# A change to a kernel

A Trainium2 kernel in Tile. Each change is traced through the code before it is run; then its result is given, and at the end why.

## The inputs

From the reference program:

~~~python
D_MODEL = 2048
BATCH = 1
SEQ = 256
DEPTH = 1
MEM_LEN = 256
BRANCH_W = D_MODEL // 2
N_BRANCH = 4
MOBA_HEADS = 8
MOBA_HEAD_DIM = BRANCH_W // MOBA_HEADS
MOBA_BLOCK = 256
MOBA_TOPK = 3
MOBA_Q_CHUNK = 16
CONV_WIDTH = 3
DSA_HEADS = 8
DSA_HEAD_DIM = BRANCH_W // DSA_HEADS
IDX_HEADS = 4
IDX_DIM = 64
DSA_TOPK_MAX = 256
DSA_Q_CHUNK = 64
MEM_HEADS = 4
MEM_HEAD_DIM = BRANCH_W // MEM_HEADS
EPS = 1e-6
SPLIT_SIZES = (BRANCH_W,) * 14 + (IDX_HEADS * IDX_DIM, IDX_DIM, IDX_HEADS) + (D_MODEL,) * N_BRANCH
IN_COLS = 14 * BRANCH_W + IDX_HEADS * IDX_DIM + IDX_DIM + IDX_HEADS + N_BRANCH * D_MODEL
kernel_name = 'hybrid_moba_conv_dsa_memory_gated'
_drawn_inputs = setup_inputs
def setup_inputs(seed: int = 0) -> dict:
    key = jax.random.key(seed)
    ks = jax.random.split(key, 11)
    f32 = jnp.float32
    x = jax.random.normal(ks[0], (BATCH, SEQ, D_MODEL), f32)
    mem = jax.random.normal(ks[1], (BATCH, MEM_LEN, D_MODEL), f32)
    ln_g = 1.0 + 0.02 * jax.random.normal(ks[2], (DEPTH, D_MODEL), f32)
    w_in = jax.random.normal(ks[3], (DEPTH, D_MODEL, IN_COLS), f32) * D_MODEL ** -0.5
    conv_w = jax.random.normal(ks[4], (DEPTH, CONV_WIDTH, BRANCH_W), f32) * CONV_WIDTH ** -0.5
    conv_b = 0.02 * jax.random.normal(ks[5], (DEPTH, BRANCH_W), f32)
    mem_ln_g = 1.0 + 0.02 * jax.random.normal(ks[6], (DEPTH, D_MODEL), f32)
    w_mem_kv = jax.random.normal(ks[7], (DEPTH, D_MODEL, 2 * BRANCH_W), f32) * D_MODEL ** -0.5
    w_branch = jax.random.normal(ks[8], (DEPTH, N_BRANCH, BRANCH_W, D_MODEL), f32) * BRANCH_W ** -0.5
    w_out = jax.random.normal(ks[9], (DEPTH, D_MODEL, D_MODEL), f32) * D_MODEL ** -0.5
    final_g = 1.0 + 0.02 * jax.random.normal(ks[10], (D_MODEL,), f32)
    return {'x': x, 'mem': mem, 'ln_g': ln_g, 'w_in': w_in, 'conv_w': conv_w, 'conv_b': conv_b,
            'mem_ln_g': mem_ln_g, 'w_mem_kv': w_mem_kv, 'w_branch': w_branch, 'w_out': w_out,
            'final_g': final_g}
def setup_inputs(seed=0):
    import zlib
    import numpy as np
    out = dict(_drawn_inputs(seed))
    spreads = {}
    factors = {'ln_g': 3.618, 'conv_b': 34.32, 'mem_ln_g': 24.45, 'final_g': 8.206}
    for name, (base, spread) in spreads.items():
        noise = np.random.default_rng([zlib.crc32(name.encode()), seed]).standard_normal(out[name].shape)
        drawn = base * np.exp(spread * noise) if base else spread * noise
        out[name] = __import__('jax').numpy.asarray(drawn.astype(out[name].dtype))
    for name, factor in factors.items():
        out[name] = (out[name] * factor).astype(out[name].dtype)
    return out
~~~

## The kernel

This version passes the check below. Lines that stand in the diff are not repeated here, as marked.

~~~python
import itertools
from contextlib import ExitStack
import concourse.bass as bass
import concourse.tile as tile
from concourse import mybir
from concourse.masks import make_identity
from concourse._compat import with_exitstack
F32 = mybir.dt.float32
F32R = mybir.dt.float32r
AF = mybir.ActivationFunctionType
ALU = mybir.AluOpType
AX = mybir.AxisListType
P = 128
T = 256
D = 2048
W = 1024
KC = D // P
NB = 512
EPS = 1e-6
NEG = -1e30
TAKEN = -3e38
TB = 256
A_Q, A_K, A_V, A_G = 0, W, 2 * W, 3 * W
C_B, C_C, C_H, C_G = 4 * W, 5 * W, 6 * W, 7 * W
S_Q, S_K, S_V, S_G = 8 * W, 9 * W, 10 * W, 11 * W
M_Q, M_G = 12 * W, 13 * W
# ... lines 27 to 54 stand in the diff
    g_m = const.tile([P, KC], F32, name="g_m")
    cw = const.tile([P, 3, 8], F32, name="cw")
    cb = const.tile([P, 8], F32, name="cb")
    nc.gpsimd.dma_start(out=g_x, in_=ln_g)
    nc.gpsimd.dma_start(out=g_m, in_=mem_ln_g)
    nc.gpsimd.dma_start(out=cw, in_=conv_w)
    nc.gpsimd.dma_start(out=cb, in_=conv_b)
    ident = const.tile([P, P], F32, name="ident")
    make_identity(nc, ident)
    warm = tmp.tile([P, 256], F32, name="sm", tag="sm")
    nc.vector.memset(warm, 0.0)
    table = const.tile([P, 2], F32, name="table")
    nc.vector.memset(table, 0.0)
    nc.scalar.activation(out=table[:, 0:1], in_=table[:, 0:1], func=AF.Copy, scale=table[:, 1:2])
    wp = bank("warm", "pp")
    for _ in range(5):
        nc.tensor.matmul(wp[:, 0:256], lhsT=warm[:, 128:256], rhs=warm, start=True, stop=True)
    mhalf = const.tile([P, 2], F32, name="mhalf")
    nc.gpsimd.memset(mhalf, -0.5)
    mask_a = const.tile([P, 384], F32, name="mask_a")
    nc.gpsimd.memset(mask_a, 0.0)
    nc.gpsimd.affine_select(out=mask_a[:, 0:128], in_=mask_a[:, 0:128], compare_op=ALU.is_ge,
                            fill=NEG, base=0, pattern=[[-1, 128]], channel_multiplier=1)
    nc.gpsimd.affine_select(out=mask_a[:, 128:384], in_=mask_a[:, 128:384], compare_op=ALU.is_ge,
                            fill=NEG, base=128, pattern=[[-1, 256]], channel_multiplier=1)
    def split(hi, lo, src):
        nc.scalar.copy(out=hi, in_=src)
# ... lines 82 to 88 stand in the diff
        c = src.shape[2]
        per, half = 4 * NB // w, 2 * NB // w
        for k0 in range(0, src.shape[1], per):
            raw = raw_tile(w)[:, :, :c]
            nc.sync.dma_start(out=raw, in_=src[:, k0:k0 + per])
            for h0 in range(0, per, half):
                hi, lo = parts_tiles(w, c)
                split(hi, lo, raw[:, h0:h0 + half])
                for k in range(half):
                    yield hi[:, k], lo[:, k], k0 + h0 + k
    def split_tokens(raw, k, g, dst):
        gs = g[:, k:k + 1]
        nc.scalar.activation(out=dst[:, 0], in_=raw, func=AF.Copy, scale=gs)
# ... lines 102 to 142 stand in the diff
        nc.scalar.activation(out=raw, in_=raw, func=AF.Square, accum_out=ss[:, t:t + 1])
    def inv_rms(ss, name):
        col = const.tile([P, 2], F32, name=name + "_col")
        nc.vector.tensor_scalar(ss, ss, 1.0 / D, EPS, op0=ALU.mult, op1=ALU.add)
        nc.gpsimd.tensor_tensor(out=col, in0=ss, in1=mhalf, op=ALU.pow)
        row = const.tile([P, T], F32, name=name + "_row")
        pr = bank("pr", "s")[:, :T]
        for t in range(2):
            nc.tensor.transpose(pr[:, t * P:(t + 1) * P], col[:, t:t + 1].to_broadcast([P, P]), ident)
        nc.vector.tensor_copy(out=row, in_=pr)
        return col, row
    def rows(r, n):
        return r.unsqueeze(1).to_broadcast([P, n, T])
# ... lines 156 to 194 stand in the diff
        return t
    def matmul3(o, a, b, start=True, stop=True, **kw):
        nc.tensor.matmul(o, lhsT=a[:, 0], rhs=b[:, 0], start=start, stop=False, **kw)
        nc.tensor.matmul(o, lhsT=a[:, 0], rhs=b[:, 1], start=False, stop=False, **kw)
# ... lines 199 to 206 stand in the diff
            s = bank("s", "s")[:, :384]
            nc.tensor.matmul(s[:, 0:128], lhsT=q[:, h, 0:128], rhs=k[:, h, 0:128], start=True, stop=True)
            matmul3(s[:, 128:384], in_parts(q[:, h, 128:256]), in_parts(k[:, h]))
            sm = tmp.tile([P, 384], F32, name="sm", tag="sm")
            nc.vector.scalar_tensor_tensor(out=sm, in0=s, scalar=scale, in1=mask, op0=ALU.mult, op1=ALU.add)
            st = tmp.tile([P, 3, 2], F32, name="st")
            pr = tmp.tile([P, 512], F32, name="pr")[:, :384]
            for t, cs in ((0, slice(0, 128)), (1, slice(128, 384))):
                nc.vector.tensor_reduce(out=st[:, 0, t:t + 1], in_=sm[:, cs], axis=AX.X, op=ALU.max, negate=True)
                nc.scalar.activation(out=pr[:, cs], in_=sm[:, cs], func=AF.Exp, bias=st[:, 0, t:t + 1],
                                     accum_out=st[:, 1, t:t + 1])
            nc.vector.reciprocal(st[:, 2], st[:, 1])
            for t, cs in ((0, slice(0, 128)), (1, slice(128, 384))):
                nc.vector.tensor_scalar(pr[:, cs], pr[:, cs], st[:, 2, t:t + 1], None, op0=ALU.mult)
            pp = bank("pp", "pp")[:, :384]
            for i in range(3):
                nc.tensor.transpose(pp[:, i * P:(i + 1) * P], pr[:, i * P:(i + 1) * P], ident)
            pt = pt_tile()
            split(pt[:, 0, 0:256], pt[:, 1, 0:256], pp[:, 0:256])
            last = pr[:, 256:384]
            nc.scalar.copy(out=last, in_=pp[:, 256:384])
            if h % 2 == 0:
                yp = halves(bank("yp", "yp"))
            hs = slice(h * P, (h + 1) * P)
            matmul3(yp[:, h % 2, :], in_parts(v[:, 0, hs]), pt[:, :, 0:256], stop=False, skip_group_check=True)
# ... lines 232 to 241 stand in the diff
            qk = [(in_parts(q[:, 2 * h + c]), in_parts(k[:, 2 * h + c])) for c in range(2)]
            for t in range(2):
                for c, (qc, kc) in enumerate(qk):
                    matmul3(s[:, t], qc[:, :, t * P:(t + 1) * P], kc, start=(c == 0), stop=(c == 1))
            st = tmp.tile([P, 3, 2], F32, name="st")
            nc.vector.tensor_reduce(out=st[:, 2], in_=s, axis=AX.X, op=ALU.max, negate=True)
            nc.vector.tensor_scalar(st[:, 0], st[:, 2], scale, None, op0=ALU.mult)
            pr = tmp.tile([P, 512], F32, name="pr").rearrange("p (t m) -> p t m", t=2)
            for t in range(2):
                nc.scalar.activation(out=pr[:, t], in_=s[:, t], func=AF.Exp, bias=st[:, 0, t:t + 1],
                                     scale=scale, accum_out=st[:, 1, t:t + 1])
            nc.vector.reciprocal(st[:, 2], st[:, 1])
            for t in range(2):
                nc.vector.tensor_scalar(pr[:, t], pr[:, t], st[:, 2, t:t + 1], None, op0=ALU.mult)
            pp = halves(bank("pp", "pp"))
            for t in range(2):
                for m in range(2):
                    nc.tensor.transpose(pp[:, m, t * P:(t + 1) * P], pr[:, t, m * P:(m + 1) * P], ident)
            pt = pt_tile().rearrange("p s (m t) -> p s m t", m=2)
            split(pt[:, 0], pt[:, 1], pp)
            yp = halves(bank("yp", "yp"))
            vm = [in_parts(v[:, m, h * 256:(h + 1) * 256]) for m in range(2)]
# ... lines 264 to 280 stand in the diff
        wp = bank("wp", "pp")
        for t in range(2):
            nc.tensor.transpose(wp[:, t * 68:(t + 1) * 68], ikw[:, t * P:(t + 1) * P], ident[0:68, 0:68])
        wi = const.tile([P, 2, 4], F32, name="wi")
        for t in range(2):
            nc.vector.tensor_scalar(wi[:, t], wp[:, t * 68 + 64:t * 68 + 68], 64 ** -0.5 * 4 ** -0.5, None,
                                    op0=ALU.mult)
        return iq, ikp, wi
    def indexer(iq, ikp, wi):
        mask = const.tile([P, 384], F32, name="mask_s")
        score = const.tile([P, 384], F32, name="score")
        m8 = const.tile([P, 8], F32, name="m8")
        for j in range(4):
            lg = bank("lg", "s")[:, :384]
            nc.tensor.matmul(lg[:, 0:128], lhsT=iq[:, j // 2, 0:128], rhs=ikp[:, j % 2, 0:128], start=True, stop=True)
            nc.tensor.matmul(lg[:, 128:384], lhsT=iq[:, j // 2, 128:256], rhs=ikp[:, j % 2], start=True, stop=True)
            rl = tmp.tile([P, 384], F32, name="sm", tag="sm")
            nc.scalar.activation(out=rl, in_=lg, func=AF.Relu)
            for t, cs in ((0, slice(0, 128)), (1, slice(128, 384))):
                w = wi[:, t, j:j + 1]
                if j == 0:
                    nc.vector.tensor_scalar(score[:, cs], rl[:, cs], w, 0.0, op0=ALU.mult, op1=ALU.add)
                else:
                    nc.vector.scalar_tensor_tensor(out=score[:, cs], in0=rl[:, cs], scalar=w, in1=score[:, cs],
                                                   op0=ALU.mult, op1=ALU.add)
        nc.vector.tensor_add(score, score, mask_a)
        for cs in (slice(0, 128), slice(128, 384)):
            for _ in range(TOPK // 8):
                nc.vector.max(out=m8, in_=score[:, cs])
                nc.vector.match_replace(out=score[:, cs], in_to_replace=m8, in_values=score[:, cs], imm_value=TAKEN)
        nc.vector.tensor_scalar(mask, score, -2e38, NEG, op0=ALU.is_gt, op1=ALU.mult)
# ... lines 312 to 344 stand in the diff
            n = 1 if k0 == 0 else 2
            for k in range(k0, k0 + 4, n):
                nc.sync.dma_start(out=xraw[:, k:k + n], in_=xT[:, k:k + n])
                for i in range(n):
                    nc.sync.dma_start(out=raw[:, k + i - k0], in_=src[:, k + i])
                for i in range(n):
# ... lines 351 to 366 stand in the diff
            raw = raw_tile(T)
            nc.sync.dma_start(out=raw, in_=memT[:, 8 * b:8 * b + 8])
            for k in range(8):
                split_tokens(raw[:, k], 8 * b + k, g_m, m_hl[b][:, k])
        else:
            square_sums(mem, b - 2, m_ss)
# ... lines 373 to 438 stand in the diff
            pp = halves(bank("pp", "s"))
            for i in range(2):
# ... lines 441 to 450 stand in the diff
    blocks = [(0, NB), (NB, NB), (2 * NB, NB), (3 * NB, 256), (3 * NB + 256, 256)]
    last = len(blocks) - 1
    ss = const.tile([P, 2, last + 1], F32, name="o_ss")
    pre = const.tile([P, 2], F32, name="o_pre")
    var = const.tile([P, 2], F32, name="o_var")
# ... lines 456 to 465 stand in the diff
            if n == last - 1:
                nc.vector.tensor_reduce(out=pre[:, t:t + 1], in_=ss[:, t, :last], axis=AX.X, op=ALU.add)
                nc.vector.tensor_scalar(pre[:, t:t + 1], pre[:, t:t + 1], 1.0 / D, EPS, op0=ALU.mult, op1=ALU.add)
            if n == last:
                nc.vector.tensor_scalar(var[:, t:t + 1], ss[:, t, n:], 1.0 / D, pre[:, t:t + 1], op0=ALU.mult,
                                        op1=ALU.add)
                nc.gpsimd.tensor_tensor(out=inv[:, t:t + 1], in0=var[:, t:t + 1], in1=mhalf[:, 0:1], op=ALU.pow)
                nc.vector.tensor_mul(o, o, fg[:, ns])
                for eng, cs in ((nc.vector, slice(0, 512)), (nc.scalar, slice(512, 1280)), (nc.vector, slice(1280, D))):
                    o = xr[t][:, cs]
                    if eng is nc.vector:
                        nc.vector.tensor_scalar(o, o, inv[:, t:t + 1], None, op0=ALU.mult)
                    else:
                        nc.scalar.activation(out=o, in_=o, func=AF.Copy, scale=inv[:, t:t + 1])
                    (nc.scalar if eng is nc.scalar else nc.sync).dma_start(out=out[t * P:(t + 1) * P, cs], in_=o)
def kernel(x, mem, ln_g, w_in, conv_w, conv_b, mem_ln_g, w_mem_kv, w_branch, w_out, final_g):
    import numpy as np
    import concourse.bacc as bacc
    from concourse.bass_utils import run_bass_kernel_spmd
    def columns(v):
        return v.reshape(-1, P).T
    def chunks(v):
        return v.reshape(-1, P, v.shape[1]).transpose(1, 0, 2)
    def blocks(v, c):
        return v.reshape(-1, P, v.shape[1] // c, c).transpose(2, 1, 0, 3)
    w, kv = w_in[0], w_mem_kv[0]
# ... lines 492 to 499 stand in the diff
        "w_branch": np.stack([blocks(v, NB) for v in w_branch[0]]), "w_out": blocks(w_out[0], NB),
        "final_g": final_g,
    }
    arrays = {f"in_{n}": np.ascontiguousarray(a) for n, a in arrays.items()}
    nc = bacc.Bacc("TRN2", target_bir_lowering=False, num_devices=1)
    args = [nc.dram_tensor(n, a.shape, mybir.dt.from_np(a.dtype), kind="ExternalInput").ap()
            for n, a in arrays.items()]
    args.append(nc.dram_tensor("out_0", (T, D), F32, kind="ExternalOutput").ap())
    with tile.TileContext(nc, schedule_with_timeline_sim=True) as tc:
        hybrid_kernel(tc, *args)
    r = run_bass_kernel_spmd(nc, [arrays], core_ids=[0])
    return r.results[0]["out_0"].reshape(x.shape)
~~~

## The check

Each version is built for the chip and then run in the instruction-level simulator with its race detector on. The run must end, and the outputs must be finite and agree with the reference within bounds. A version can fail by a data race, a semaphore race, a deadlock, NaN or inf, wrong values, a read of memory that it has not written, or a refusal by the build. The simulator fills memory that was never written with NaN and refuses most reads of bytes that still belong to an earlier tile. Tile gives a tile its slot at its first write; tiles of one tag take their slots in the order in which the code first writes them, while other ready work may be reordered; a deadlock over slots is found when the kernel is built. The race detector takes semaphore waits and drains, with what follows from them, as order. Queue order serves between TensorE's matmuls and transposes, except in the row-tile case below; on another engine it does not order a compute instruction's write after an earlier compute instruction's read, whatever the distance. It also counts as data races, when nothing orders them, two engines on one PSUM bank and 32-partition quadrant, reads included; two matmuls from different row tiles of one tiling mode into one bank and quadrant; and two Pool instructions in which different Q7 cores both read or both write the same 16 partitions, the cores being counted from each operand's start partition. A wait on an engine's compute instruction covers its earlier compute instructions. Most reads of SBUF or PSUM bytes last written under another tensor's name are refused, padding included.

## Change 1, to the kernel above

~~~diff
--- before.py
+++ after.py
@@ -27,28 +27,28 @@
 I_ALL = 14 * W
 N_IDX = 324
 R_0 = 14 * W + N_IDX
-SECTIONS = [(c, W) for c in (A_Q, A_K, A_G, C_B, C_C, C_H, C_G, S_Q, S_K, S_G, M_Q, M_G)]
+BR_A, BR_C, BR_S, BR_M = 0, 1, 2, 3
+SECTIONS = [(c, W) for c in (A_Q, A_K, A_V, A_G, C_B, C_C, C_H, C_G, S_Q, S_K, S_V, S_G, M_G)] + [(R_0, 4 * D)]
 FIRST = {}
 for _c, _n in SECTIONS:
-    FIRST[_c] = sum(n for c, n in SECTIONS if c < _c) // TB
-BR_A, BR_C, BR_S, BR_M = 0, 1, 2, 3
-V_S, V_A, GATES = 0, 2, 4
+    FIRST[_c] = sum(n for c, n in SECTIONS[:[c for c, _ in SECTIONS].index(_c)]) // NB
 TOPK = 64
 @with_exitstack
-def hybrid_kernel(ctx, tc, x, xT, mem, memT, ln_g, mem_ln_g, w_t, w_n, w_idx, conv_w, conv_b, w_mem_k, w_mem_v,
+def hybrid_kernel(ctx, tc, x, xT, mem, memT, ln_g, mem_ln_g, w_mq, w_n, w_idx, conv_w, conv_b, w_mem_k, w_mem_v,
                   w_branch, w_out, final_g, out):
     nc = tc.nc
     PS = bass.MemoryType.PSUM
     const = ctx.enter_context(tc.tile_pool(name="const", bufs=1))
     big = ctx.enter_context(tc.tile_pool(name="big", bufs=1))
-    rawp = ctx.enter_context(tc.tile_pool(name="rawp", bufs=3))
+    rawp = ctx.enter_context(tc.tile_pool(name="rawp", bufs=4))
     spl = ctx.enter_context(tc.tile_pool(name="spl", bufs=4))
     prt = ctx.enter_context(tc.tile_pool(name="prt", bufs=4))
     ptp = ctx.enter_context(tc.tile_pool(name="ptp", bufs=1))
     tmp = ctx.enter_context(tc.tile_pool(name="tmp", bufs=2))
     banks = ctx.enter_context(tc.tile_pool(name="banks", bufs=1, space=PS))
-    def bank(name, tag="acc"):
-        return banks.tile([P, NB], F32, name=name, tag=tag, bufs={"acc": 4, "s": 2}.get(tag, 1))
+    def bank(name, tag):
+        return banks.tile([P, NB], F32, name=name, tag=tag, bufs=1 if tag in ("pp", "yp") else 2)
+    turn = itertools.cycle("ab")
     def halves(b):
         return b.rearrange("p (n t) -> p n t", n=2)
     g_x = const.tile([P, KC], F32, name="g_x")
@@ -82,7 +82,7 @@
         nc.vector.tensor_sub(out=lo, in0=src, in1=hi.bitcast(F32))
     def raw_tile(c):
         return rawp.tile([P, 4 * NB], F32, name="raw", tag="raw").rearrange("p (k c) -> p k c", c=c)
-    def parts_tiles(w, c):
+    def parts_tiles(w=NB, c=NB):
         return [spl.tile([P, 2 * NB], F32R, name=n, tag=n).rearrange("p (k c) -> p k c", c=w)[:, :, :c]
                 for n in ("hi", "lo")]
     def split_weights(src, w):
@@ -102,41 +102,112 @@
         nc.vector.scalar_tensor_tensor(out=dst[:, 1], in0=raw, scalar=gs, in1=dst[:, 0].bitcast(F32),
                                        op0=ALU.mult, op1=ALU.subtract)
     def products_t(o, hi, lo, k, nk, act):
-        nc.tensor.matmul(o, lhsT=hi, rhs=act(k), start=(k == 0), stop=False)
-        nc.tensor.matmul(o[:, 1], lhsT=lo, rhs=act(k)[:, 0], start=False, stop=(k == nk - 1))
+        a = act(k)
+        nc.tensor.matmul(o, lhsT=hi, rhs=a[:, 0], start=(k == 0), stop=False)
+        nc.tensor.matmul(o, lhsT=hi, rhs=a[:, 1], start=False, stop=False)
+        nc.tensor.matmul(o, lhsT=lo, rhs=a[:, 0], start=False, stop=(k == nk - 1))
     def project_t(src, act):
         nk, c = src.shape[1:]
-        acc = [halves(bank("acc")) for _ in range(0, c, P)]
+        tag = next(turn)
+        acc = [bank("acc", tag)[:, :T] for _ in range(0, c, P)]
         for hi, lo, k in split_weights(src, TB):
             for j, c0 in enumerate(range(0, c, P)):
                 c1 = min(c0 + P, c)
                 products_t(acc[j][:c1 - c0], hi[:, c0:c1], lo[:, c0:c1], k, nk, act)
         return acc
-    def sum_t(dst, acc, row=None, rows=P):
+    def copy_t(dst, acc, rows=P):
         for j, a in enumerate(acc):
-            low = tmp.tile([P, T], F32, name="low")
-            nc.scalar.copy(out=low[:rows], in_=a[:rows, 1])
-            nc.vector.tensor_add(dst[:, j], a[:rows, 0], low[:rows])
-            if row is not None:
-                nc.vector.tensor_mul(dst[:, j], dst[:, j], row[:rows])
+            nc.scalar.copy(out=dst[:, j], in_=a[:rows])
     def products(o, ah, al, hi, lo, start, stop):
         nc.tensor.matmul(o, lhsT=ah, rhs=hi, start=start, stop=False)
         nc.tensor.matmul(o, lhsT=ah, rhs=lo, start=False, stop=False)
         nc.tensor.matmul(o, lhsT=al, rhs=hi, start=False, stop=stop)
-    def project(srcs, act, name, t_outer=False):
-        nk = srcs[0].shape[1]
-        acc = [[bank(name)[:, :src.shape[2]] for src in srcs] for t in range(2)]
-        parts = [split_weights(src, src.shape[2]) for src in srcs]
+    def project(src, act, name, t_outer=False):
+        nk, c = src.shape[1:]
+        tag = next(turn)
+        acc = [bank(name, tag)[:, :c] for t in range(2)]
+        parts = split_weights(src, c)
         if t_outer:
-            held = list(parts[0])
-            steps = ((p, t, 0) for t in range(2) for p in held)
+            held = list(parts)
+            steps = ((p, t) for t in range(2) for p in held)
         else:
-            steps = ((p, t, n) for k0 in range(0, nk, 4) for n in range(len(srcs))
-                     for p in itertools.islice(parts[n], 4) for t in range(2))
-        for (hi, lo, k), t, n in steps:
+            steps = ((p, t) for p in parts for t in range(2))
+        for (hi, lo, k), t in steps:
             a = act(k)[:, :, t * P:(t + 1) * P]
-            products(acc[t][n], a[:, 0], a[:, 1], hi, lo, k == 0, k == nk - 1)
+            products(acc[t], a[:, 0], a[:, 1], hi, lo, k == 0, k == nk - 1)
         return acc
+    def quarter(src, k0):
+        raw = raw_tile(NB)
+        nc.sync.dma_start(out=raw, in_=src[:, k0:k0 + 4])
+        return raw
+    def quarter_parts(raw):
+        for h in (0, 2):
+            hi, lo = parts_tiles()
+            split(hi, lo, raw[:, h:h + 2])
+            for i in range(2):
+                yield hi[:, i], lo[:, i], h + i
+    def sums_of(act, sums):
+        f = rawp.tile([P, 4 * NB], F32, name="f", tag="raw").rearrange("p (q k t) -> p q k t", q=2, t=T)
+        g = rawp.tile([P, 4 * NB], F32, name="g", tag="raw").rearrange("p (s k t) -> p s k t", s=4, t=P)
+        for i in range(2):
+            nc.vector.tensor_add(f[:, i], act(4 * i, 4)[:, :, 0].bitcast(F32), act(4 * i, 4)[:, :, 1].bitcast(F32))
+        a11, a21, a12, a22 = (f[:, i, :, t * P:(t + 1) * P] for i in range(2) for t in range(2))
+        nc.vector.tensor_add(g[:, 0], a21, a22)
+        nc.vector.tensor_sub(out=g[:, 1], in0=g[:, 0], in1=a11)
+        nc.vector.tensor_sub(out=g[:, 2], in0=a11, in1=a21)
+        nc.vector.tensor_sub(out=g[:, 3], in0=a12, in1=g[:, 1])
+        for i in range(4):
+            split(sums[:, i, :, 0], sums[:, i, :, 1], g[:, i])
+    def product(o, a, raw, start, stop):
+        for hi, lo, k in quarter_parts(raw):
+            al = a(k)
+            products(o, al[:, 0], al[:, 1], hi, lo, start and k == 0, stop and k == 3)
+    def plain(o, act, src, k0, stop):
+        for hi, lo, k in quarter_parts(quarter(src, k0)):
+            for t in range(2):
+                a = act(k0 + k)[:, :, t * P:(t + 1) * P]
+                products(o[t], a[:, 0], a[:, 1], hi, lo, False, stop and k == 3)
+    def by_halves(srcs, act, sums, nat, done):
+        tag, other = next(turn), {"a": "b", "b": "a"}
+        x = bank("x", tag)
+        v = bank("v", other[tag])
+        y = bank("y", tag)
+        z = bank("z", other[tag])
+        n0, n1 = ((nat[:, t, n * NB:(n + 1) * NB] for t in range(2)) for n in range(2))
+        (n00, n10), (n01, n11) = n0, n1
+        def a(i, t):
+            return lambda k: act(4 * i + k)[:, :, t * P:(t + 1) * P]
+        def s(i):
+            return lambda k: sums[:, i, k]
+        b11 = quarter(srcs[0], 0)
+        b12 = quarter(srcs[1], 0)
+        product(x, a(0, 0), b11, True, True)
+        nc.vector.tensor_sub(out=b11, in0=b12, in1=b11)
+        nc.scalar.copy(out=n00, in_=x)
+        product(v, s(0), b11, True, True)
+        b22 = quarter(srcs[1], 4)
+        nc.vector.tensor_sub(out=b11, in0=b22, in1=b11)
+        product(x, s(1), b11, False, True)
+        nc.scalar.copy(out=n01, in_=x)
+        nc.vector.tensor_add(n01, v, n01)
+        nc.vector.tensor_sub(out=b12, in0=b22, in1=b12)
+        product(x, s(2), b12, False, True)
+        nc.scalar.copy(out=n11, in_=x)
+        product(z, s(3), b22, True, False)
+        plain((z, v), act, srcs[1], 8, False)
+        b21 = quarter(srcs[0], 4)
+        nc.vector.tensor_sub(out=b11, in0=b21, in1=b11)
+        product(x, a(1, 1), b11, False, False)
+        plain((z, v), act, srcs[1], 12, True)
+        for t, (o, i) in enumerate(((n01, z), (n11, v))):
+            nc.vector.tensor_add(o, i, o)
+            done(t, 1, o, False)
+        product(y, a(1, 0), b21, True, False)
+        for k0 in (8, 12):
+            plain((y, x), act, srcs[0], k0, k0 == 12)
+        done(1, 0, x, True)
+        nc.vector.tensor_add(n00, y, n00)
+        done(0, 0, n00, False)
     def square_sums(src, t, ss):
         raw = rawp.tile([P, D], F32, name="raw", tag="raw")
         nc.sync.dma_start(out=raw, in_=src[t * P:(t + 1) * P])
@@ -156,39 +227,61 @@
     x_hl = big.tile([P, KC, 2, T], F32R, name="x_hl", tag="xhl")
     def x_act(k):
         return x_hl[:, k]
-    def w_sec(c0):
-        return [w_t[FIRST[c0] + b] for b in range(4)]
-    def to_heads(name, src, act, hook=None):
+    def columns(c0, nat, done, halved, srcs=None):
+        if srcs is None:
+            srcs = [w_n[FIRST[c0] + n] for n in range(2)]
+        if halved:
+            return by_halves(srcs, x_act, x_sums, nat, done)
+        for n in range(2):
+            acc = project(srcs[n], x_act, "r")
+            for t in range(2):
+                done(t, n, acc[t], True)
+    def part(nat, t, n):
+        return nat[:, t, n * NB:(n + 1) * NB]
+    def nat_tile(name, tag="nat"):
+        return big.tile([P, 2, W], F32, name=name, tag=tag)
+    def kept(nat):
+        def done(t, n, src, psum):
+            if psum:
+                nc.scalar.copy(out=part(nat, t, n), in_=src)
+        return done
+    def through(nat, func):
+        def done(t, n, src, psum):
+            nc.scalar.activation(out=part(nat, t, n), in_=src, func=func)
+        return done
+    def times(nat, dst):
+        def done(t, n, src, psum):
+            nc.vector.tensor_mul(part(dst, t, n), src, part(dst, t, n))
+        return done
+    def transposed(nat, done):
+        for c in range(0, 8, 2):
+            pp = halves(bank("tp", "s"))
+            for i in range(2):
+                for t in range(2):
+                    nc.tensor.transpose(pp[:, i, t * P:(t + 1) * P], nat[:, t, (c + i) * P:(c + i + 1) * P], ident)
+            done(c, pp)
+    def to_heads(name, c0, halved):
         dst = big.tile([P, 8, T], F32, name=name, tag=name)
-        for b in range(4):
-            acc = project_t(src[b], act)
-            if hook is not None:
-                hook(b)
-            sum_t(dst[:, 2 * b:2 * b + 2], acc)
+        nat = nat_tile("n" + name)
+        columns(c0, nat, kept(nat), halved)
+        transposed(nat, lambda c, pp: nc.scalar.copy(out=dst[:, c:c + 2], in_=pp))
         return dst
-    def to_gate(c0):
-        dst = to_heads("gt", w_sec(c0), x_act)
-        for b in range(2):
-            s = dst[:, 4 * b:4 * b + 4]
-            nc.scalar.activation(out=s, in_=s, func=AF.Silu)
+    def to_values(c0, halved):
+        dst = nat_tile("vv", "vv")
+        columns(c0, dst, kept(dst), halved)
         return dst
-    def to_values(srcs, act, col=None):
-        dst = big.tile([P, 2, W], F32, name="vv", tag="vv")
-        for n in range(2):
-            acc = project([srcs[n]], act, "v")
-            for t in range(2):
-                d = dst[:, t, n * NB:(n + 1) * NB]
-                if col is None:
-                    nc.scalar.copy(out=d, in_=acc[t][0])
-                else:
-                    nc.vector.tensor_scalar(d, acc[t][0], col[:, t:t + 1], None, op0=ALU.mult)
-        return dst
-    def gate_y(yp, gt, y, c):
-        yt = tmp.tile([P, 2, T], F32, name="yt", tag="yt")
-        nc.vector.tensor_mul(yt, yp, gt[:, c:c + 2])
-        split(y[:, c:c + 2, 0], y[:, c:c + 2, 1], yt)
-    def y_parts():
-        return big.tile([P, 8, 2, T], F32R, name="y", tag="y")
+    def gated(gate, val):
+        y = big.tile([P, 8, 2, T], F32R, name="y", tag="y")
+        def done(c, pp):
+            yt = tmp.tile([P, 2, T], F32, name="yt", tag="yt")
+            nc.vector.tensor_mul(yt, pp, val[:, c:c + 2])
+            split(y[:, c:c + 2, 0], y[:, c:c + 2, 1], yt)
+        transposed(gate, done)
+        return y
+    def to_gate(c0, val, halved):
+        nat = nat_tile("gate")
+        columns(c0, nat, through(nat, AF.Silu), halved)
+        return gated(nat, val)
     def in_parts(src):
         t = prt.tile([P, 2, T], F32R, name="part", tag="part")[:, :, :src.shape[-1]]
         split(t[:, 0], t[:, 1], src)
@@ -199,8 +292,7 @@
         nc.tensor.matmul(o, lhsT=a[:, 1], rhs=b[:, 0], start=False, stop=stop, **kw)
     def pt_tile():
         return ptp.tile([P, 2, 512], F32R, name="pt", tag="pt")
-    def masked_attention(q, k, v, gt, mask):
-        y = y_parts()
+    def masked_attention(q, k, v, mask):
         scale = P ** -0.5
         yp = None
         for h in range(8):
@@ -232,10 +324,8 @@
             nc.tensor.matmul(yp[:, h % 2, 128:256], lhsT=v[:, 1, hs], rhs=last, start=False, stop=True,
                              skip_group_check=True)
             if h % 2 == 1:
-                gate_y(yp, gt, y, h - 1)
-        return y
-    def memory_attention(q, k, v, gt):
-        y = y_parts()
+                nc.scalar.copy(out=q[:, h - 1:h + 1], in_=yp)
+    def memory_attention(q, k, v):
         scale = 256 ** -0.5
         for h in range(4):
             s = halves(bank("s", "s"))
@@ -264,17 +354,15 @@
             for c in range(2):
                 for m in range(2):
                     matmul3(yp[:, c], vm[m][:, :, c * P:(c + 1) * P], pt[:, :, m], start=(m == 0), stop=(m == 1))
-            gate_y(yp, gt, y, 2 * h)
-        return y
+            nc.scalar.copy(out=q[:, 2 * h:2 * h + 2], in_=yp)
     def indexer_parts():
         acc = project_t(w_idx[:, :, 0:TB], x_act)
-        iq = const.tile([P, 2, T], F32, name="iq")
-        sum_t(iq, acc)
+        it = big.tile([P, 8, T], F32, name="it", tag="qt")
+        iq, ikp = it[:, 0:2], it[:, 2:4]
+        copy_t(iq, acc)
         acc = project_t(w_idx[:, :, TB:], x_act)
-        ikw = const.tile([68, 1, T], F32, name="ikw")
-        sum_t(ikw, acc, rows=68)
-        ikw = ikw[:, 0]
-        ikp = const.tile([P, 2, T], F32, name="ikp")
+        copy_t(it[0:68, 4:5], acc, rows=68)
+        ikw = it[0:68, 4]
         nc.gpsimd.memset(ikp, 0.0)
         nc.gpsimd.dma_start(out=ikp[0:64, 0], in_=ikw[0:64])
         nc.gpsimd.dma_start(out=ikp[64:128, 1], in_=ikw[0:64])
@@ -312,33 +400,31 @@
         nc.vector.tensor_tensor(out=mask, in0=mask, in1=mask_a, op=ALU.min)
         return mask
     state = {"merged": None}
-    def merge_branch(b, y, after=None):
+    def gate_columns(b, j, halved):
+        sig = nat_tile("sig")
+        columns(None, sig, through(sig, AF.Sigmoid), halved, [w_n[FIRST[R_0] + 4 * b + 2 * j + n] for n in range(2)])
+        return sig
+    def merge(b, j, sig, y, after=None):
         first = state["merged"] is None
         if first:
             state["merged"] = big.tile([P, 2, D], F32, name="merged", tag="m16a")
         merged = state["merged"]
-        for j in range(2):
-            sig = big.tile([P, 2, W], F32, name="sig", tag="m16b")
-            for i in range(2):
-                acc = project([w_n[GATES + 4 * b + 2 * j + i]], x_act, "r")
-                for t in range(2):
-                    nc.scalar.activation(out=sig[:, t, i * NB:(i + 1) * NB], in_=acc[t][0], func=AF.Sigmoid)
-            for i in range(2):
-                n = 2 * j + i
-                acc = project([w_branch[b, n]], lambda k: y[:, k], "w")
-                for t in range(2):
-                    m = merged[:, t, n * NB:(n + 1) * NB]
-                    g = sig[:, t, i * NB:(i + 1) * NB]
-                    if first:
-                        nc.vector.tensor_mul(m, acc[t][0], g)
-                    else:
-                        nc.vector.tensor_mul(g, acc[t][0], g)
-                        nc.vector.tensor_add(m, m, g)
-                if after is not None:
-                    after(n, merged)
-    def first_columns(c0, dst):
-        src = w_t[FIRST[c0]:FIRST[c0] + 2].rearrange("b p k c -> p k b c")
-        outs = [halves(bank("first", tag)) for tag in ("acc", "acc", "s", "s")]
+        for i in range(2):
+            n = 2 * j + i
+            acc = project(w_branch[b, n], lambda k: y[:, k], "w")
+            for t in range(2):
+                m = merged[:, t, n * NB:(n + 1) * NB]
+                g = part(sig, t, i)
+                if b == BR_M:
+                    nc.vector.tensor_mul(m, acc[t], g)
+                else:
+                    nc.vector.tensor_mul(g, acc[t], g)
+                    nc.vector.tensor_add(m, m, g)
+            if after is not None:
+                after(n, merged)
+    def first_columns(dst):
+        src = w_mq[0:2].rearrange("b p k c -> p k b c")
+        outs = [bank("first", tag)[:, :T] for tag in "aabb"]
         xraw = big.tile([P, KC, T], F32, name="xraw", tag="m16b")
         for k0 in range(0, KC, 4):
             raw = raw_tile(NB).rearrange("p k (b c) -> p k b c", b=2)
@@ -351,16 +437,16 @@
                     if (k + i) % 2 == 0:
                         hi, lo = parts_tiles(NB, NB)
                     split_tokens(xraw[:, k + i], k + i, g_x, x_hl[:, k + i])
-                    h, l = hi[:, (k + i) % 2], lo[:, (k + i) % 2]
-                    split(h, l, raw[:, k + i - k0].rearrange("p b c -> p (b c)"))
+                    h, lw = hi[:, (k + i) % 2], lo[:, (k + i) % 2]
+                    split(h, lw, raw[:, k + i - k0].rearrange("p b c -> p (b c)"))
                     for j in range(4):
                         js = slice(j * P, (j + 1) * P)
-                        products_t(outs[j], h[:, js], l[:, js], k + i, KC, x_act)
-        sum_t(dst[:, 0:4], outs)
+                        products_t(outs[j], h[:, js], lw[:, js], k + i, KC, x_act)
+        copy_t(dst[:, 0:4], outs)
     x_ss = const.tile([P, 2], F32, name="x_ss")
     m_ss = const.tile([P, 2], F32, name="m_ss")
     q = big.tile([P, 8, T], F32, name="qt", tag="qt")
-    first_columns(M_Q, q)
+    first_columns(q)
     m_hl = [big.tile([P, 8, 2, T], F32R, name=n, tag=n) for n in ("m16a", "m16b")]
     def load_mem(b):
         if b in (0, 1):
@@ -373,66 +459,75 @@
     def m_act(k):
         return m_hl[k // 8][:, k % 8]
     for b in range(2, 4):
-        acc = project_t(w_sec(M_Q)[b], x_act)
+        acc = project_t(w_mq[b], x_act)
         load_mem(b - 2)
-        sum_t(q[:, 2 * b:2 * b + 2], acc)
-    for t in range(2):
-        square_sums(x, t, x_ss)
-    x_col, x_row = inv_rms(x_ss, "x")
-    nc.vector.tensor_mul(q, q, rows(x_row, 8))
-    for b in (2, 3):
-        load_mem(b)
+        copy_t(q[:, 2 * b:2 * b + 2], acc)
+    norm = {}
     def normalize(b):
         ks = slice(4 * b, 4 * b + 4)
         xn = rawp.tile([P, 4 * NB], F32, name="xn", tag="raw")[:, :4 * T].rearrange("p (k t) -> p k t", t=T)
         nc.vector.tensor_add(xn, x_hl[:, ks, 0].bitcast(F32), x_hl[:, ks, 1].bitcast(F32))
-        nc.vector.tensor_mul(xn, xn, rows(x_row, 4))
+        nc.vector.tensor_mul(xn, xn, rows(norm["x_row"], 4))
         split(x_hl[:, ks, 0], x_hl[:, ks, 1], xn)
-    k = to_heads("kt", w_mem_k, m_act, normalize)
+    def x_norm():
+        norm["x_row"] = inv_rms(x_ss, "x")[1]
+        nc.vector.tensor_mul(q, q, rows(norm["x_row"], 8))
+    beside = {0: [lambda: square_sums(x, 0, x_ss)], 1: [lambda: square_sums(x, 1, x_ss), x_norm],
+              2: [lambda: normalize(0), lambda: load_mem(2)], 3: [lambda: normalize(1), lambda: load_mem(3)]}
+    k = big.tile([P, 8, T], F32, name="kt", tag="kt")
+    for b in range(4):
+        acc = project_t(w_mem_k[b], m_act)
+        for step in beside[b]:
+            step()
+        copy_t(k[:, 2 * b:2 * b + 2], acc)
     m_col, m_row = inv_rms(m_ss, "m")
     nc.vector.tensor_mul(k, k, rows(m_row, 8))
-    v = to_values([w_mem_v[0], w_mem_v[1]], m_act, m_col)
-    gt = to_gate(M_G)
-    y = memory_attention(q, k, v, gt)
-    idx = indexer_parts()
-    merge_branch(BR_M, y)
-    mask_s = indexer(*idx)
-    q = to_heads("qt", w_sec(S_Q), x_act)
-    k = to_heads("kt", w_sec(S_K), x_act)
-    v = to_values([w_n[V_S], w_n[V_S + 1]], x_act)
-    gt = to_gate(S_G)
-    y = masked_attention(q, k, v, gt, mask_s)
-    merge_branch(BR_S, y)
-    q = to_heads("qt", w_sec(A_Q), x_act)
-    k = to_heads("kt", w_sec(A_K), x_act)
-    v = to_values([w_n[V_A], w_n[V_A + 1]], x_act)
-    gt = to_gate(A_G)
-    y = masked_attention(q, k, v, gt, mask_a)
-    merge_branch(BR_A, y)
-    cc = to_heads("qt", w_sec(C_C), x_act)
+    v = nat_tile("vv", "vv")
+    for n in range(2):
+        acc = project(w_mem_v[n], m_act, "v")
+        normalize(2 + n)
+        for t in range(2):
+            nc.vector.tensor_scalar(part(v, t, n), acc[t], m_col[:, t:t + 1], None, op0=ALU.mult)
+    x_sums = big.tile([P, 4, 4, 2, P], F32R, name="x_sums", tag="m16b")
+    sums_of(lambda k0, n: x_hl[:, k0:k0 + n], x_sums)
+    memory_attention(q, k, v)
+    def finish(b, gate, val, halved, after=None):
+        sig = gate_columns(b, 0, False)
+        y = to_gate(gate, val, False) if gate is not None else val
+        merge(b, 0, sig, y, after)
+        sig = gate_columns(b, 1, halved)
+        merge(b, 1, sig, y, after)
+    finish(BR_M, M_G, q, True)
+    mask_s = indexer(*indexer_parts())
+    q = to_heads("qt", S_Q, True)
+    k = to_heads("kt", S_K, True)
+    v = to_values(S_V, True)
+    masked_attention(q, k, v, mask_s)
+    finish(BR_S, S_G, q, True)
+    q = to_heads("qt", A_Q, True)
+    k = to_heads("kt", A_K, True)
+    v = to_values(A_V, True)
+    masked_attention(q, k, v, mask_a)
+    finish(BR_A, A_G, q, True)
+    uu = nat_tile("uu", "vv")
+    columns(C_C, uu, kept(uu), True)
+    nat = nat_tile("ch")
+    columns(C_H, nat, times(nat, uu), True)
     u = big.tile([P, 8, T + 2], F32, name="u", tag="kt")
     nc.gpsimd.memset(u[:, :, 0:2], 0.0)
-    for b in range(4):
-        acc = project_t(w_sec(C_H)[b], x_act)
-        us, cs = u[:, 2 * b:2 * b + 2, 2:], cc[:, 2 * b:2 * b + 2]
-        sum_t(us, acc)
-        nc.vector.tensor_mul(us, us, cs)
+    transposed(uu, lambda c, pp: nc.scalar.copy(out=u[:, c:c + 2, 2:], in_=pp))
+    cc = big.tile([P, 8, T], F32, name="cc", tag="qt")
     for c in range(8):
         o = cc[:, c]
         nc.vector.tensor_scalar(o, u[:, c, 2:], cw[:, 2, c:c + 1], cb[:, c:c + 1], op0=ALU.mult, op1=ALU.add)
         for i in (1, 0):
             nc.vector.scalar_tensor_tensor(out=o, in0=u[:, c, i:i + T], scalar=cw[:, i, c:c + 1], in1=o,
                                            op0=ALU.mult, op1=ALU.add)
-    bt = to_heads("vv", w_sec(C_B), x_act)
-    for b in range(2):
-        s = slice(4 * b, 4 * b + 4)
-        nc.vector.tensor_mul(bt[:, s], bt[:, s], cc[:, s])
-    gt = to_gate(C_G)
-    y = y_parts()
-    for b in range(2):
-        s = slice(4 * b, 4 * b + 4)
-        nc.vector.tensor_mul(bt[:, s], bt[:, s], gt[:, s])
-        split(y[:, s, 0], y[:, s, 1], bt[:, s])
+    bg = nat_tile("bg", "vv")
+    columns(C_G, bg, through(bg, AF.Silu), True)
+    nat = nat_tile("cb")
+    columns(C_B, nat, times(nat, bg), True)
+    y = gated(bg, cc)
     mt = big.tile([P, KC, 2, T], F32R, name="mt", tag="xhl")
     def parts_of(n, merged):
         for c in range(4 * n, 4 * n + 4, 2):
@@ -441,10 +536,10 @@
                 for t in range(2):
                     nc.tensor.transpose(pp[:, i, t * P:(t + 1) * P], merged[:, t, (c + i) * P:(c + i + 1) * P], ident)
             split(mt[:, c:c + 2, 0], mt[:, c:c + 2, 1], pp)
-    merge_branch(BR_C, y, after=parts_of)
+    finish(BR_C, None, y, True, after=parts_of)
     xr = [big.tile([P, D], F32, name=f"xr{t}", tag=tag) for t, tag in ((0, "qt"), (1, "kt"))]
     fg = big.tile([P, D], F32, name="fg", tag="vv")
-    junk = big.tile([P, 2, NB], F32, name="junk", tag="gt")
+    junk = big.tile([P, 2, NB], F32, name="junk", tag="nat")
     for t in range(2):
         nc.gpsimd.dma_start(out=xr[t], in_=x[t * P:(t + 1) * P])
     nc.gpsimd.dma_start(out=fg, in_=final_g.partition_broadcast(P))
@@ -456,10 +551,10 @@
     inv = const.tile([P, 2], F32, name="o_inv")
     for n, (c0, c) in enumerate(blocks):
         ns = slice(c0, c0 + c)
-        acc = project([w_out[c0 // NB][:, :, c0 % NB:c0 % NB + c]], lambda k: mt[:, k], "o", t_outer=(n == last))
+        acc = project(w_out[c0 // NB][:, :, c0 % NB:c0 % NB + c], lambda k: mt[:, k], "o", t_outer=(n == last))
         for t in range(2):
             o = xr[t][:, ns]
-            nc.vector.tensor_add(o, acc[t][0], o)
+            nc.vector.tensor_add(o, acc[t], o)
             nc.scalar.activation(out=junk[:, t, :c], in_=o, func=AF.Square, accum_out=ss[:, t, n:n + 1])
             if n < last:
                 nc.vector.tensor_mul(o, o, fg[:, ns])
@@ -492,8 +587,8 @@
     arrays = {
         "x": x[0], "xT": chunks(x[0].T), "mem": mem[0], "memT": chunks(mem[0].T),
         "ln_g": columns(ln_g[0]), "mem_ln_g": columns(mem_ln_g[0]),
-        "w_t": np.concatenate([blocks(w[:, c:c + n], TB) for c, n in SECTIONS]),
-        "w_n": np.concatenate([blocks(w[:, c:c + n], NB) for c, n in ((S_V, W), (A_V, W), (R_0, 4 * D))]),
+        "w_mq": blocks(w[:, M_Q:M_Q + W], TB),
+        "w_n": np.concatenate([blocks(w[:, c:c + n], NB) for c, n in SECTIONS]),
         "w_idx": chunks(w[:, I_ALL:I_ALL + N_IDX]),
         "conv_w": conv_w[0].reshape(3, 8, P).transpose(2, 0, 1), "conv_b": columns(conv_b[0]),
         "w_mem_k": blocks(kv[:, :W], TB), "w_mem_v": blocks(kv[:, W:], NB),
~~~

### Trace

1. Inventory, in diff order.
   - Header: `SECTIONS` and `FIRST` are recounted in NB blocks. `V_S, V_A, GATES` go. `rawp` bufs 3 to 4. `bank` needs a tag, with "a", "b", "s" at 2 and "pp", "yp" at 1.
   - `products_t`, `project_t`, `copy_t`: three 256-column matmuls replace two, and `low` goes.
   - `project` takes one source and a tag from `turn`.
   - New: `quarter`, `quarter_parts`, `sums_of`, `product`, `plain`, `by_halves`.
   - New: `columns`, `part`, `nat_tile` (pool `big`, tag "nat" by default), `kept`, `through`, `times`, `transposed`, `gated`; `to_heads`, `to_values` and `to_gate` are rewritten.
   - The attentions write their result into `q`. The indexer uses `it` in tag "qt".
   - `gate_columns` and `merge` replace `merge_branch`. `first_columns` uses banks a, a, b, b.
   - The main sequence is rewritten round `finish`, with `x_sums` in tag "m16b". Conv goes through natural tiles. `junk` moves to tag "nat". Host arrays `w_mq` and `w_n`.

2. `FIRST`. Thirteen sections of 1024 columns give two blocks each, so A_Q is 0, A_K 2, A_V 4, up to M_G 24, and R_0 is 26. Gates take 16 blocks, 26 to 41, and `FIRST[R_0] + 4 * b + 2 * j + n` reaches 26+12+2+1 = 41. The host concatenates the same list. Indices agree.

3. Space in bytes per partition.
   - `big`: xhl 32768, m16a and m16b 16384 each, qt, kt, vv, nat 8192 each, y 16384, total 114688.
   - `rawp` 32768, `spl` 32768, `prt` 8192, `ptp` 4096.
   - `tmp`: sm 3072, st 64, pr 4096, yt 4096, total 11328.
   - `const` about 7840, now without iq, ikw, ikp.
   - The sum is 211680, against about 212,800. It fits by about 1,100. PSUM is 2+2+2+1+1 = 8 banks, exactly full.

4. Do the `rawp` slots in `by_halves` run out? First writes go b11, b12, b22, quarter 8, b21, quarter 12. Four slots hold the first four. b21 needs b12's slot, whose last use is `product(x, s(2), b12, False, True)`, issued earlier. Quarter 12 needs b22's, whose last use is `product(z, s(3), b22, True, False)`, also earlier. No cycle in this tag. In PSUM, x and y share one tag, v and z the other, two slots each, and the earlier holders are evacuated beforehand.

5. Is the algebra of `by_halves` right? x holds P1 = A11·B11. b11 becomes T1 = B12−B11, and v = S1·T1 = P5. b11 becomes T2 = B22−T1, and x adds S2·T2, giving U2. `n01` = U2+P5. b12 becomes T3 = B22−B12, and x adds S3·T3, giving U3. z = S4·B22 = P3. b11 becomes B21−T2, and x adds A22 times it, giving U3−P4. y = A12·B21. With quarters 8 and 12 added this is Winograd's form. The later matmuls have start=False in a bank where the same group's first matmul set the bits, so they add, as the Trainium skill's PSUM page describes. The formula holds.

6. Which regions do `n00` and `n01` name? `n0, n1 = ((nat[:, t, n * NB:(n + 1) * NB] for t in range(2)) for n in range(2))` makes two inner generators before either body runs. Unpacking exhausts the outer one, leaving its `n` at 1, and both inner bodies read that one variable. So `(n00, n10), (n01, n11) = n0, n1` gives `n00` and `n01` the same 512 columns, `nat[:, 0, 512:1024]`. P1 is overwritten by U2, and under `kept` the columns `nat[:, 0, 0:512]` are never written, since `done(0, 0, n00, False)` copies nothing. `to_heads("qt", S_Q, True)` then transposes them. That is a fault in the code, a read of bytes written under an earlier name. Whether execution arrives there depends on the build.

7. Tag "nat", one slot, since `big` has bufs=1. Its users in order up to the first branch: `finish(BR_M, M_G, q, True)` calls `sig = gate_columns(b, 0, False)`, whose `sig = nat_tile("sig")` takes the default tag. With halved False, `through` writes all four parts of sig by sigmoid from PSUM. sig now owns the only slot.
   Next in `finish`: `y = to_gate(gate, val, False) if gate is not None else val`. M_G is not None, so `nat = nat_tile("gate")` asks for tag "nat" again, and its first write is the Silu activation.
   Only after that does `merge(b, 0, sig, y, after)` run, with `g = part(sig, t, i)` read by `nc.vector.tensor_mul(m, acc[t], g)`.

8. Can the sig reads move ahead of the gate's first write? The multiply needs `acc` from `project(w_branch[b, n], lambda k: y[:, k], "w")`. Each such product reads y over all eight chunks. y is written in `gated`, from transposes of `nat` (the "gate" tile). So: gate's first write needs the release of sig; the release needs every reader of sig, the multiplies in `merge`; these need y; y needs gate written. A closed cycle, and reordering cannot open it because every link is a data dependency or the slot.

9. Does another line give sig a second slot? `nat_tile` has the signature `(name, tag="nat")` and calls `big.tile([P, 2, W], F32, name=name, tag=tag)` with no bufs argument. A different name does not separate slots; the tag does. The old sig had tag "m16b" and the old gate "gt", so they were apart; "m16b" is now `x_sums`, kept live to the last halved call. Nothing opens the cycle.

10. Remaining places. `it` in tag "qt" follows q, last read by the BR_M gating before `indexer_parts`; S_Q then takes it after the indexer. Its partitions 68 to 127 in column 4 stay unwritten, but readers use `it[0:68, 4]` only. `x_sums` in "m16b" is first written after `project(w_mem_v[n], ...)` has read `m_hl[1]`. `u` in "kt" gets its two leading columns by memset and the rest from `transposed`. `sums_of` keeps f and g as two of four raw slots, with nothing else of that tag between. These close.

11. Ranking. The aliasing of step 6 would surface only in a run, at S_Q. The cycle of steps 7 to 9 is met in the very first `finish`, on every schedule, when slots are assigned, before any simulation. Forecast: the build finds the slot deadlock on tag "nat" between `sig` and `gate`.

Verdict before the run: it deadlocks (chance of passing: 2 in 100).

### Result

The version deadlocked.

~~~text
DeadlockException: Deadlock detected!
Tile it_3093 (needed by I-3166, InstMemset from kernel.py::366) is waiting for a slot of tag 'qt' of pool 'big' (bufs=1); all of that tag's slots are held by qt_116.
Tile gate_2064 (needed by I-2203, InstActivation from kernel.py::250) is waiting for a slot of tag 'nat' of pool 'big' (bufs=1); all of that tag's slots are held by sig_1783.
Tile hi_2459 (needed by I-2461, InstTensorCopy from kernel.py::81) is waiting for a slot of tag 'hi' (without tag= or offset=, a tile's tag is its name) of pool 'spl' (bufs=4); all of that tag's slots are held by hi_2387, hi_2403, hi_2421, hi_2437.
Tile raw_2578 (needed by I-2579, InstDMACopy from kernel.py::141) is waiting for a slot of tag 'raw' (without tag= or offset=, a tile's tag is its name) of pool 'rawp' (bufs=4); all of that tag's slots are held by raw_2457, raw_2491, raw_2532, raw_2534.
If the tiles on a line above must be live at the same time, raise bufs= for their tag or give some of them another tag.
  line 603, in kernel: with tile.TileContext(nc, schedule_with_timeline_sim=True) as tc:
~~~

## Trying a fix

Steps 7 to 9 found it: gate_2064 waits on tag 'nat' (bufs=1), held by sig_1783; the it, hi and raw lines likely follow. The gate needs another slot, and "kt" is dead after attention. Step 6's n00/n01 aliasing needs an eager inner list.

~~~diff
--- before.py
+++ after.py
@@ -174,5 +174,5 @@
         y = bank("y", tag)
         z = bank("z", other[tag])
-        n0, n1 = ((nat[:, t, n * NB:(n + 1) * NB] for t in range(2)) for n in range(2))
+        n0, n1 = ([nat[:, t, n * NB:(n + 1) * NB] for t in range(2)] for n in range(2))
         (n00, n10), (n01, n11) = n0, n1
         def a(i, t):
@@ -280,5 +280,5 @@
         return y
     def to_gate(c0, val, halved):
-        nat = nat_tile("gate")
+        nat = nat_tile("gate", "kt")
         columns(c0, nat, through(nat, AF.Silu), halved)
         return gated(nat, val)
~~~

In each gated finish, k has had its last read before the gate's first write, and the gate is transposed into y before the next kt tile is written, so sig and gate no longer compete. The gate's 8192 bytes fit the existing kt slot, leaving the space total unchanged. Lists bind both halves correctly. The main remaining risk is a refusal or wrong value in by_halves, which no run has reached, where closed accumulation groups are resumed with start=False. Chance of passing: 79 in 100.

The patched version stopped with an error in the simulator.

~~~text
RuntimeError: I-2585: start=False matmul into x_2528 outside an open accumulation group in that PSUM bank (none started, already stopped, or the data belongs to another group): missing start=True?
~~~

### A second try, on top of the first

The slot deadlock is gone; a fault it hid now shows. The run stopped in the simulator at I-2585, a start=False matmul into x_2528. In by_halves, product(x, a(0, 0), b11, True, True) closes x's group before n00 is copied. product(x, s(1), b11, False, True) then resumes that closed group, and the s(2) and a(1, 1) products do so again. v has the same slip: s(0) closes it, plain resumes it. Step 5 judged the bits, not the groups. A repair can make every group whole and carry U2 and U3 elsewhere. n10 is free until the end, so it can hold them in SBUF without a new tile; skipping the group check would only hide the fault.

~~~diff
--- before.py
+++ after.py
@@ -163,9 +163,9 @@
             al = a(k)
             products(o, al[:, 0], al[:, 1], hi, lo, start and k == 0, stop and k == 3)
-    def plain(o, act, src, k0, stop):
+    def plain(o, act, src, k0, stop, starts=(False, False)):
         for hi, lo, k in quarter_parts(quarter(src, k0)):
             for t in range(2):
                 a = act(k0 + k)[:, :, t * P:(t + 1) * P]
-                products(o[t], a[:, 0], a[:, 1], hi, lo, False, stop and k == 3)
+                products(o[t], a[:, 0], a[:, 1], hi, lo, starts[t] and k == 0, stop and k == 3)
     def by_halves(srcs, act, sums, nat, done):
         tag, other = next(turn), {"a": "b", "b": "a"}
@@ -188,15 +188,16 @@
         b22 = quarter(srcs[1], 4)
         nc.vector.tensor_sub(out=b11, in0=b22, in1=b11)
-        product(x, s(1), b11, False, True)
-        nc.scalar.copy(out=n01, in_=x)
-        nc.vector.tensor_add(n01, v, n01)
+        product(x, s(1), b11, True, True)
+        nc.vector.tensor_add(n10, x, n00)
+        nc.vector.tensor_add(n01, v, n10)
         nc.vector.tensor_sub(out=b12, in0=b22, in1=b12)
-        product(x, s(2), b12, False, True)
-        nc.scalar.copy(out=n11, in_=x)
+        product(x, s(2), b12, True, True)
+        nc.vector.tensor_add(n10, x, n10)
+        nc.vector.tensor_add(n11, v, n10)
         product(z, s(3), b22, True, False)
-        plain((z, v), act, srcs[1], 8, False)
+        plain((z, v), act, srcs[1], 8, False, (False, True))
         b21 = quarter(srcs[0], 4)
         nc.vector.tensor_sub(out=b11, in0=b21, in1=b11)
-        product(x, a(1, 1), b11, False, False)
+        product(x, a(1, 1), b11, True, False)
         plain((z, v), act, srcs[1], 12, True)
         for t, (o, i) in enumerate(((n01, z), (n11, v))):
@@ -206,5 +207,6 @@
         for k0 in (8, 12):
             plain((y, x), act, srcs[0], k0, k0 == 12)
-        done(1, 0, x, True)
+        nc.vector.tensor_add(n10, x, n10)
+        done(1, 0, n10, False)
         nc.vector.tensor_add(n00, y, n00)
         done(0, 0, n00, False)
~~~

Each of x, v, y and z now starts its groups with start=True and is read only after a stop. n10 carries U2, then U3, and finally receives the remaining products; n01 and n11 take P5 while v still holds it. All done callbacks accept an SBUF source in place. No tile or byte is added. The residual risk is a later fault not yet reached in the conv branch or the outputs, or accuracy of the halves method. Chance of passing: 83 in 100.

The patched version passed the check.

The run confirms that both patches together pass; the patched version was not run on a chip. The first cures the slot cycle by parting the tiles, and the aliasing by eager lists; no run tested the list hunk alone. The second makes the accumulation groups whole, as the simulator's check asks. Try 2's "would only hide the fault" is false: the reopened groups add correctly by the bits. Given up are the running sums in `x` and `v`. Building `y` before `sig` in `finish` could also break the cycle.

## Why change 1 failed

The deciding rule is in the check's text: a tile gets its slot at its first write, tiles of one tag are first written in code order, and a cycle over slots is found at build. Before the change the two tiles had different tags, `m16b` and `gt`.

The second fault has another rule. Where the group check is not skipped, the simulator takes a `start=False` matmul only inside an open accumulation group, and `stop=True` closes the group. Reordering or slots do not enter into it. Before the change the projections ran each group from its first chunk to its last without reopening it.

The Trainium skill's PSUM page says that setting `last_mm` has no observable effect, and that a matmul without `first_mm` adds where the bit is set. The bits of `x` and `v` stayed set, so here only the checker objects; the last patch gives it whole groups, with the sums carried in SBUF.

On a chip. The build stops while the instructions are being ordered, so no program exists and nothing reaches a chip.

The trace in hindsight. The forecast was right, by the real cause: steps 7 to 9 decide it.

Step 3 is false in "kt, vv, nat 8192 each": `u` has tag "kt" and takes 8 x 258 x 4 = 8256, so `big` holds 114752, not 114688. With the other terms as given, the sum is 211744 and about 1,100 bytes remain; it still fits.

Step 4 lists six quarters; `for k0 in (8, 12)` at the end adds two.

Step 5 has the algebra right, but "the same group's first matmul" is false for the resumed products: `stop=True` had closed those groups of `x` and `v`. The bits allow the addition; the simulator refused it.

Step 6's fault is real in the code and was never run, since the first try already mended it. Step 11 is false in "would surface only in a run, at S_Q": a run would stop before S_Q, at the reopened group in the first halved `gate_columns`, in `finish(BR_M, M_G, q, True)`. For the same reason step 6 is false where it lets only the build decide whether execution arrives at S_Q. Without the group check that `gate_columns` would already have computed wrong values. The patched version's inner lists fix `n` at once.

To carry over. When a change moves tiles onto a shared tag, check for each tile that must wait for a slot whether the last readers of the tiles holding the slots depend on its own first write; if no slot can come free without it, the build deadlocks. More slots, another tag, or another code order whose dependencies do not close a cycle opens it. Then check what the deadlock hid: the simulator's group check wants every `start=False` matmul that does not skip it in a group that is still open, while on the chip the written-bits decide whether it adds.
